# A change to a kernel

A Trainium2 kernel in raw Bass. Each change is traced through the code before it is run; then its result is given, and at the end why.

## The inputs

From the reference program:

~~~python
D_MODEL = 2048
BATCH = 1
SEQ = 256
DEPTH = 1
DEC_BATCH = 1
DEC_SEQ = 64
PAST_LEN = 512
CHUNK = 64
Q_BLOCK = 128
EPS = 1e-6
NEG_INF = -1e30
D_FF = 5632
DA_HEADS = 8
DA_HALF = 64
DA_HEAD_DIM = 2 * DA_HALF
DA_WIDTH = DA_HEADS * DA_HEAD_DIM
MLA_HEADS = 8
Q_LORA = 512
KV_LORA = 256
QK_NOPE = 128
QK_ROPE = 64
QK_HEAD = QK_NOPE + QK_ROPE
V_HEAD = 128
MLA_WIDTH = MLA_HEADS * V_HEAD
MIX_WIDTH = DA_WIDTH + MLA_WIDTH
IN_COLS = 3 * DA_WIDTH + Q_LORA + KV_LORA + QK_ROPE
ROPE_THETA = 10000.0
kernel_name = "hymba_diffattn_mla_macaron_stream"
_drawn_inputs = setup_inputs
def setup_inputs(seed: int = 0) -> dict:
    key = jax.random.key(seed)
    ks = jax.random.split(key, 32)
    f32 = jnp.float32
    L = DEPTH
    def nrm(k, shape, scale=1.0):
        return jax.random.normal(k, shape, f32) * scale
    def gain(k, n):
        return 1.0 + 0.05 * nrm(k, (L, n))
    return {
        "x_prompt": nrm(ks[0], (BATCH, SEQ, D_MODEL)),
        "x_sample": nrm(ks[1], (DEC_BATCH, DEC_SEQ, D_MODEL)),
        "cache_da_k": nrm(ks[2], (L, DEC_BATCH, PAST_LEN, DA_HEADS, DA_HEAD_DIM)),
        "cache_da_v": nrm(ks[3], (L, DEC_BATCH, PAST_LEN, DA_HEADS, DA_HEAD_DIM)),
        "cache_mla_ckv": nrm(ks[4], (L, DEC_BATCH, PAST_LEN, KV_LORA)),
        "cache_mla_krope": nrm(ks[5], (L, DEC_BATCH, PAST_LEN, QK_ROPE)),
        "ffn1_norm": gain(ks[6], D_MODEL),
        "ffn1_w_gate": nrm(ks[7], (L, D_MODEL, D_FF), D_MODEL ** -0.5),
        "ffn1_w_up": nrm(ks[8], (L, D_MODEL, D_FF), D_MODEL ** -0.5),
        "ffn1_w_down": nrm(ks[9], (L, D_FF, D_MODEL), D_FF ** -0.5),
        "mix_norm": gain(ks[10], D_MODEL),
        "w_in": nrm(ks[11], (L, D_MODEL, IN_COLS), D_MODEL ** -0.5),
        "da_lambda_q1": nrm(ks[12], (L, DA_HALF), 0.1),
        "da_lambda_k1": nrm(ks[13], (L, DA_HALF), 0.1),
        "da_lambda_q2": nrm(ks[14], (L, DA_HALF), 0.1),
        "da_lambda_k2": nrm(ks[15], (L, DA_HALF), 0.1),
        "da_subln": gain(ks[16], DA_HEAD_DIM),
        "mla_q_norm": gain(ks[17], Q_LORA),
        "mla_w_uq": nrm(ks[18], (L, Q_LORA, MLA_HEADS * QK_HEAD), Q_LORA ** -0.5),
        "mla_kv_norm": gain(ks[19], KV_LORA),
        "mla_w_ukv": nrm(ks[20], (L, KV_LORA, MLA_HEADS * (QK_NOPE + V_HEAD)), KV_LORA ** -0.5),
        "w_out": nrm(ks[21], (L, MIX_WIDTH, D_MODEL), MIX_WIDTH ** -0.5),
        "ffn2_norm": gain(ks[22], D_MODEL),
        "ffn2_w_gate": nrm(ks[23], (L, D_MODEL, D_FF), D_MODEL ** -0.5),
        "ffn2_w_up": nrm(ks[24], (L, D_MODEL, D_FF), D_MODEL ** -0.5),
        "ffn2_w_down": nrm(ks[25], (L, D_FF, D_MODEL), D_FF ** -0.5),
        "final_norm": 1.0 + 0.05 * nrm(ks[26], (D_MODEL,)),
    }
def setup_inputs(seed=0):
    import zlib
    import numpy as np
    out = dict(_drawn_inputs(seed))
    spreads = {}
    factors = {'cache_mla_krope': 2.711, 'da_lambda_q2': 8.0, 'mla_q_norm': 8.0, 'ffn2_norm': 3.25}
    for name, (base, spread) in spreads.items():
        noise = np.random.default_rng([zlib.crc32(name.encode()), seed]).standard_normal(out[name].shape)
        drawn = base * np.exp(spread * noise) if base else spread * noise
        out[name] = jnp.asarray(drawn.astype(out[name].dtype))
    for name, factor in factors.items():
        out[name] = (out[name] * factor).astype(out[name].dtype)
    return out
~~~

## The kernel

This version passes the check below. Parts that the changes do not touch are left out, as marked.

~~~python
from contextlib import ExitStack
import numpy as np
import concourse.bass as bass
from concourse import mybir
F32 = mybir.dt.float32
F32R = mybir.dt.float32r
ALU = mybir.AluOpType
ACT = mybir.ActivationFunctionType
AX_X = mybir.AxisListType.X
P = 128
D = 2048
KT = D // P
# ... lines 13 to 30 left out
EPS = 1e-6
# ... lines 32 to 51 left out
U_OA2 = U_UQ + 3
U_UKV = (U_OA2 + 2, U_OA2 + 4)
U_OA3 = (U_OA2 + 3, U_OA2 + 5)
U_OB = U_OA2 + 6
U_F2 = U_OB + 8
U_END = U_F2 + FFN_UNITS
GR_Z = FFN_GROUPS
GR_OA = GR_Z + 8
GR_UQ = GR_OA + 2
GR_ROPE = GR_UQ + 3
GR_OA2 = GR_ROPE + 1
GR_OA3 = GR_OA2 + 1
GR_OB = GR_OA3 + 1
GR_F2 = GR_OB + 8
H_STEPS = PARTS - 1 + 4
Z_COLS = [0, 1024, 2048, 512, 1536, 2560, 3072, 3584]
Z_WIDTH = [UC] * 7 + [KVL + ROPE]
Z_TILE = [3, 0, 1, 2]
W_ALL = 15488
X_TOK, S_ROWS, S_LROWS = 0, 11904, 12032
F_GS, F_H, F_SQ, F_ACC, F_V, F_T = 6144, 7424, 8704, 9984, 11264, 11584
D_QT, D_KT, D_VTOK, D_CKT, D_CV, D_P, D_AT, D_P3, D_CST, D_O0 = (
    0, 1280, 2560, 4096, 6144, 8192, 11008, 12032, 12160, 14208)
D_VT, D_KTOK, D_O1, D_QD = D_CST, D_P, D_P, D_CST + 1280
M_QN, M_QR, M_KN, M_WUV, M_VM, M_KR, M_P, M_AT = 0, 2560, 3840, 5120, 7168, 10752, 11584, 12992
M_CQ, M_CKV, M_KRAW, M_SQ, M_V, M_Y, M_T, M_CTOK = 0, 3840, 4480, 4800, 6080, 6400, 6720, 11584
M_QABS, M_QRD = 14400, 14976
M_SQ2, M_CCT, M_CCKV, M_CKR, M_RT = 7168, 8704, 9728, 12608, 13120
M_WUKT, M_OLAT = M_P, M_AT + 768
M_CNEW, M_CTNEW = 8192, 8320
JOB_HB = 9
J_UKT, J_K, J_QABS, J_V = (0, 1), (2, 3, 5, 6), 4, (7, 8)
PW, DPW = 1344, 1408
PH = SEQ + P
# ... lines 86 to 92 stand in the diff
          ffn2_norm, ffn2_gate, ffn2_up, ffn2_down, final_norm, table,
          y_prompt, y_sample, k_prompt, v_prompt, ckv_prompt, kr_prompt,
          k_sample, v_sample, ckv_sample, kr_sample):
    ctx = ExitStack()
    with ctx:
        def sb(name, shape, dt):
            return ctx.enter_context(nc.sbuf_tensor(name, shape, dt))
        def sem(name):
            return ctx.enter_context(nc.semaphore(name))
        xT = sb("xT", [P, KT, T], F32)
        mov_hi = sb("mov_hi", [P, KT, T], F32R)
        mov_lo = sb("mov_lo", [P, KT, T], F32R)
        raw = sb("raw", [P, RAW_SLOTS, UK * UC], F32)
        w_hi = sb("w_hi", [P, SPLIT_SLOTS, UK * UC], F32R)
        w_lo = sb("w_lo", [P, SPLIT_SLOTS, UK * UC], F32R)
        h_hi = sb("h_hi", [P, 2 * NTOK], F32R)
        h_lo = sb("h_lo", [P, 2 * NTOK], F32R)
        work = sb("work", [P, W_ALL], F32)
        tab = sb("tab", [P, C_ALL], F32)
        ones = sb("ones", [P, P], F32)
        gains = sb("gains", [P, G_ALL], F32)
# ... lines 114 to 120 stand in the diff
        ident = tab[:, C_ID:C_ID + P]
        id_in = sem("id_in")
        tab_in = sem("tab_in")
        gains_first = sem("gains_first")
        gains_in = sem("gains_in")
        gains_turned = sem("gains_turned")
        gains_set = sem("gains_set")
        lam_in = sem("lam_in")
        x_first = [sem(f"x_first{t}") for t in range(3)]
        x_in = [sem(f"x_in{q}") for q in range(4)]
        first_in = [sem(f"first_in{k}") for k in range(UK - 1)]
        raw_in = [sem(f"raw_in{i}") for i in range(RAW_SLOTS)]
        ck_in = sem("ck_in")
        cv_in = sem("cv_in")
        cc_in = sem("cc_in")
        wuv_in = sem("wuv_in")
        first_hi = sem("first_hi")
        first_lo = sem("first_lo")
        hi_done = sem("hi_done")
        lo_done = sem("lo_done")
        unit_used = sem("unit_used")
        drained = sem("drained")
        x_padded = sem("x_padded")
        x_turned = sem("x_turned")
        x_copied = sem("x_copied")
        x_hi = sem("x_hi")
        x_lo = sem("x_lo")
        x_sums = sem("x_sums")
        x_mean = sem("x_mean")
        x_root = sem("x_root")
        x_spread = sem("x_spread")
        x_rstd = sem("x_rstd")
        mov_hi_done = sem("mov_hi_done")
        mov_lo_done = sem("mov_lo_done")
# ... lines 155 to 171 left out
        scores_ready = sem("scores_ready")
        biased = sem("biased")
        max_ready = sem("max_ready")
        exp_done = sem("exp_done")
        rows_ready = sem("rows_ready")
        prompt_ready = sem("prompt_ready")
        at_ready = sem("at_ready")
        at_copied = sem("at_copied")
        fill_ready = sem("fill_ready")
        fill_drained = sem("fill_drained")
        pad_zero = sem("pad_zero")
        olat_ready = sem("olat_ready")
        olat_copied = sem("olat_copied")
        o_ready = sem("o_ready")
        o_split = sem("o_split")
        o_copied = sem("o_copied")
        o_hi_done = sem("o_hi_done")
        o_lo_done = sem("o_lo_done")
        lam_sq = sem("lam_sq")
        lam_sum = sem("lam_sum")
        lam_exp = sem("lam_exp")
        lam_ready = sem("lam_ready")
        n_sq = sem("n_sq")
        n_folded = sem("n_folded")
        n_sum = sem("n_sum")
        n_mean = sem("n_mean")
        n_root = sem("n_root")
        n_out = sem("n_out")
        n_hi = sem("n_hi")
        n_lo = sem("n_lo")
        swap_ready = sem("swap_ready")
        roped = sem("roped")
        c_ready = sem("c_ready")
        k_stored = sem("k_stored")
# ... lines 206 to 211 stand in the diff
        acc_ready = sem("acc_ready")
        y_last = sem("y_last")
        y_gained = sem("y_gained")
        sq_folded = sem("sq_folded")
        tok_set = sem("tok_set")
        tok_sum = sem("tok_sum")
        tok_mean = sem("tok_mean")
        tok_root = sem("tok_root")
        tok_rstd = sem("tok_rstd")
        y_turned = sem("y_turned")
        y_even = sem("y_even")
        y_odd = sem("y_odd")
        ones_set = sem("ones_set")
        dve_chain = sem("dve_chain")
        act_chain = sem("act_chain")
        def wk(at, n, rows=slice(0, P)):
            return work[rows, at:at + n]
        def wk3(at, a, b, rows=slice(0, P)):
            return work[rows, at:at + a * b].rearrange("p (a b) -> p a b", a=a)
        def p_at(h):
            return D_P3 if h % HB == HB - 1 else D_P + DPW * (h % 2)
        def x_part(q, t):
            r0, rows = TOK[t]
            cols = slice(UC * q, UC * q + UC)
            return x_prompt[0, r0:r0 + rows, cols] if t < 2 else x_sample[0, :, cols]
        def x_tokens(q, t):
            return wk(X_TOK + t * D + UC * q, UC, slice(0, TOK[t][1]))
        def x_bank(j):
            return 4 + j % 4
        def y_rows(n):
            j, t, r0, rows = Y_JOBS[n]
            return (y_prompt[0, r0:r0 + rows, UC * j:UC * j + UC] if t < 2
                    else y_sample[0, :, UC * j:UC * j + UC])
        def y_tokens(n):
            j, t, r0, rows = Y_JOBS[n]
            return wk(Y_TOK + t * D + UC * j, UC, slice(0, rows))
# ... lines 248 to 295 left out
        def _(sp):
            def load(n, i, src, width=UC):
                if n >= RAW_SLOTS:
                    sp.wait_ge(lo_done, n - RAW_SLOTS + 1 + 12 * i)
                if n - RAW_SLOTS in U_UKV:
                    sp.wait_ge(job_ready, JOB_KV + JOB_HB * U_UKV.index(n - RAW_SLOTS) + J_UKT[1] + 1)
                dst = raw[:, n % RAW_SLOTS, :].rearrange("p (k c) -> p k c", k=UK)[:, :, 0:width]
                sp.dma_start(dst, src).then_inc(raw_in[n % RAW_SLOTS], 16)
            sp.dma_start(tab[:, 0:C_STACK], table[:, 0:C_STACK]).then_inc(id_in, 16)
            def x_load(q):
                for t in range(3):
                    sp.dma_start(x_tokens(q, t), x_part(q, t)).then_inc(x_in[q] if q else x_first[t], 16)
            def ffn_loads(u0, gate, up, down):
                if u0 == 0:
                    x_load(0)
                    for k in range(UK):
                        sp.dma_start(raw[:, 0, UC * k:UC * k + UC], gate[0, P * k:P * k + P, 0:UC]
# ... lines 313 to 321 left out
                if u0 == 0:
                    sp.dma_start(tab[:, C_STACK:C_ALL], table[:, C_STACK:C_ALL]).then_inc(tab_in, 16)
                with sp.Fori(0, PARTS - 1) as i:
# ... lines 325 to 333 left out
            def z_loads(z):
                for q in range(4):
                    n = U_Z + 4 * z + q
                    if z in (3, 6):
                        sp.wait_ge(lo_done, n - RAW_SLOTS + 1)
                        c = Z_COLS[z] + P * Z_TILE[q]
                        sp.dma_start(raw[:, n % RAW_SLOTS, :].rearrange("p (k c) -> p k c", k=KT),
# ... lines 341 to 347 left out
                load(n, 0, block_of(w_out, UC * rows, UC * cols))
            def ukv_load(hb):
                n = U_UKV[hb]
                sp.wait_ge(lo_done, n - RAW_SLOTS + 1)
                sp.dma_start(raw[:, n % RAW_SLOTS, :].rearrange("p (k c) -> p k c", k=2),
                             w_ukv[0, :, 1024 * hb:1024 * hb + 1024].rearrange("(k p) c -> p k c", p=P)
                             ).then_inc(raw_in[n % RAW_SLOTS], 16)
            for c in range(2):
                for q in range(2):
                    out_load(U_OA + 2 * c + q, q, c)
            uq = w_uq[0].rearrange("(k p) (h c) -> p k h c", p=P, c=QKH)
            for j in range(3):
                n = U_UQ + j
                sp.wait_ge(lo_done, n - RAW_SLOTS + 1)
                for k in range(UK):
                    dst = raw[:, n % RAW_SLOTS, UC * k:UC * k + UC]
                    if j == 0:
                        dst = dst.rearrange("p (h c) -> p h c", c=ROPE)
                        src = uq[:, k, :, DH:QKH]
                    else:
                        dst = dst.rearrange("p (h c) -> p h c", c=DH)
                        src = uq[:, k, HB * (j - 1):HB * j, 0:DH]
                    sp.dma_start(dst, src).then_inc(raw_in[n % RAW_SLOTS], 16)
            for q in range(2):
                out_load(U_OA2 + q, q, 2)
            sp.wait_ge(n_out, 4)
            for k in range(2):
                sp.dma_start(wk3(M_WUV + HEADS * DH * k, HEADS, DH),
                             w_ukv[0, P * k:P * k + P, :].rearrange("p (h v c) -> p h v c", v=2, c=DH)[:, :, 1, :]
                             ).then_inc(wuv_in, 16)
            for hb in range(2):
                ukv_load(hb)
                out_load(U_OA3[hb], hb, 3)
            for q in range(2):
# ... lines 382 to 391 stand in the diff
        @block.gpsimd
        def _(pool):
            pool.memset(ones[:, :], 1.0).then_inc(ones_set, 1)
            pool.wait_ge(raw_in[0], 16)
            for c, v in enumerate((lq1, lq2, lk1, lk2)):
                pool.dma_start(wk(S_LROWS, HALF, slice(c, c + 1)), v).then_inc(lam_in, 16)
            for col, g, n in ((G_MIX, mix_norm[0], KT), (G_F2, ffn2_norm[0], KT), (G_FIN, final_norm, KT),
                              (G_SUB, da_subln[0], 1), (G_Q, q_norm[0], 4), (G_KV, kv_norm[0], 2)):
                pool.dma_start(wk(S_ROWS, P, slice(col, col + n)),
                               g.rearrange("(j p) -> j p", p=P)).then_inc(gains_in, 16)
            def add_squares(e):
                for q in range(1, 4):
                    pool.wait_ge(squared, 4 * (e - 1) + q + 1)
                    if 3 * (e - 1) + q - 1 > 0:
                        pool.wait_ge(sq_added, 3 * (e - 1) + q - 1)
                    pool.tensor_tensor(wk(F_ACC, 4 * T), wk(F_ACC, 4 * T), wk(F_SQ, 4 * T),
                                       ALU.add).then_inc(sq_added, 1)
            def scale_gate(f, i):
                pool.wait_ge(silu_done, PARTS * f + 1 + i)
                pool.tensor_tensor(wk3(F_GS, 4, T), wk3(F_GS, 4, T), R4, ALU.mult).then_inc(gate_scaled, 1)
            def store_tokens(at, width, col, dst_prompt, dst_sample, stored):
                for t, (r0, rows) in enumerate(TOK):
                    dst = (dst_prompt[r0:r0 + rows, col:col + width] if t < 2
                           else dst_sample[:, col:col + width])
                    pool.dma_start(dst, wk(at[t], width, slice(0, rows))).then_inc(stored, 16)
            kp = k_prompt[0, 0].rearrange("s h d -> s (h d)")
            ks = k_sample[0, 0].rearrange("s h d -> s (h d)")
            vp = v_prompt[0, 0].rearrange("s h d -> s (h d)")
            vs = v_sample[0, 0].rearrange("s h d -> s (h d)")
            ck = cache_k[0, 0].rearrange("s h d -> s (h d)").rearrange("(k p) c -> p k c", p=P)
            cv = cache_v[0, 0].rearrange("s h d -> s (h d)").rearrange("(k p) c -> p k c", p=P)
            def mix_traffic():
                for hf in range(2):
                    cols = slice(UC * hf, UC * hf + UC)
                    if hf == 0:
                        pool.wait_ge(mov_lo_done, 4)
                    else:
                        pool.wait_ge(n_out, 1)
                    pool.dma_start(wk3(D_CST, 4, UC), ck[:, :, cols]).then_inc(ck_in, 16)
                    pool.dma_start(wk3(D_CV, 4, UC), cv[:, :, cols]).then_inc(cv_in, 16)
                    pool.wait_ge(job_drained, 10 * hf + 3)
                    store_tokens([D_KTOK + UC * t for t in range(3)], UC, UC * hf, kp, ks, k_stored)
                    pool.wait_ge(job_drained, 10 * hf + 7)
                    pool.memset(wk(D_QD, UC), 0.0).then_inc(qd_zero, 1)
                    pool.wait_ge(job_drained, 10 * hf + 10)
                    store_tokens([D_VTOK + UC * t for t in range(3)], UC, UC * hf, vp, vs, v_stored)
                pool.wait_ge(o_copied, 8)
                pool.dma_start(wk3(M_CCKV, 4, KVL),
                             cache_ckv[0, 0].rearrange("(k p) c -> p k c", p=P)).then_inc(cc_in, 16)
                kr_src = cache_kr[0, 0].rearrange("(k p) c -> p k c", p=P)
                for half in range(2):
                    pool.dma_start(wk3(M_CKR, 4, P)[:, :, ROPE * half:ROPE * half + ROPE],
                                 kr_src).then_inc(cc_in, 16)
            for f in range(2):
                scale_gate(f, 0)
                with pool.Fori(0, PARTS - 1) as i:
                    scale_gate(f, i + 1)
                if f == 0:
# ... lines 450 to 455 stand in the diff
                act.wait_ge(raw_in[n % RAW_SLOTS], raw_value(n, i))
                if n >= SPLIT_SLOTS:
                    act.wait_ge(unit_used, n - SPLIT_SLOTS + 1 + 12 * i)
                if cols is None:
                    act.copy(w_hi[:, n % SPLIT_SLOTS, :], raw[:, n % RAW_SLOTS, :]).then_inc(hi_done, 1)
                else:
                    for c, (to, at, w) in enumerate(cols):
                        last = act.copy(unit_cols(w_hi, n % SPLIT_SLOTS, to, w),
                                        unit_cols(raw, n % RAW_SLOTS, at, w))
                    last.then_inc(hi_done, 1)
            def next_hi(s, i=0):
                if s + 1 < U_END:
                    hi(s + 1, i, KV_COLS if U_Z + 28 <= s + 1 < U_Z + 32 else None)
            def moving_hi(e, q, col):
                for j in range(4 * q, 4 * q + 4):
                    last = act.activation(mov_hi[:, j, :], xT[:, j, :], ACT.Copy, scale=gains[:, col + j:col + j + 1])
                last.then_inc(mov_hi_done, 1)
            def square(e, q):
                if q >= 2 and e < 3:
                    act.wait_ge(sq_added, 3 * (e - 1) + q - 1)
                if q == 2 and e == 3:
                    act.wait_ge(sq_folded, 1)
                act.activation(wk(F_ACC if q == 0 else F_SQ, 4 * T),
                               xT[:, 4 * q:4 * q + 4, :].rearrange("p a b -> p (a b)"),
                               ACT.Square).then_inc(squared, 1)
            def root(e):
                act.wait_ge(mean_ready, e)
                act.activation(wk(F_T, T), wk(F_V, T), ACT.Sqrt).then_inc(root_ready, 1)
            def ffn(f, u0, g0):
                def silu(i):
                    act.wait_ge(drained, (g0 + 3 + 6 * (i - 1)) if not isinstance(i, int) else (g0 + 1))
                    act.activation(wk(F_GS, 4 * T), wk(F_GS, 4 * T), ACT.Silu).then_inc(silu_done, 1)
                def split_h(g, i):
                    act.wait_ge(drained, g + 1 + 6 * i)
# ... lines 490 to 551 left out
                def gain(j):
                    return act.activation(xT[:, j, :], xT[:, j, :], ACT.Copy, scale=gains[:, G_FIN + j:G_FIN + j + 1])
# ... lines 554 to 571 left out
                for q in range(4):
                    next_hi(u0 + FFN_UNITS - 4 + q)
                    if f == 1 and q == 0:
                        act.wait_ge(tok_set, 1)
                        act.activation(tok[:, 11:12], tok[:, 10:11], ACT.Sqrt)
# ... lines 577 to 593 left out
            def x_tile_hi(j):
                act.wait_ge(x_turned, j + 1)
                act.activation(mov_hi[:, j, :], ps[:, x_bank(j), 0:T], ACT.Copy,
                               scale=gains[:, G_F1 + j:G_F1 + j + 1]).then_inc(x_hi, 1)
# ... lines 598 to 604 left out
            def sum_x(t):
# ... lines 606 to 612 left out
                act.activation(wk(F_SQ, D, slice(0, rows)), wk(X_TOK + t * D, D, slice(0, rows)), ACT.Square,
                               accum_out=xs[0:rows, t:t + 1]).then_inc(x_sums, 1)
            def x_roots():
                act.wait_ge(x_mean, 1)
                act.activation(xs[:, 3:6], xs[:, 0:3], ACT.Sqrt).then_inc(x_root, 1)
            act.wait_ge(tok_set, 1)
            act.activation(tok[:, 11:12], tok[:, 10:11], ACT.Copy, scale=tok[:, 9:10])
# ... lines 620 to 649 left out
            def exps(c, src, p, scale):
                act.wait_ge(max_ready, c + 1)
                st = stat[:, c % 2, :]
                for k, (a, w) in enumerate(SEGS):
                    last = act.activation(wk(p + a, w), src(a, w), ACT.Exp, bias=st[:, 5 + k:6 + k],
                                          scale=scale, accum_out=st[:, 10 + k:11 + k])
                last.then_inc(exp_done, 1)
            def norm_root(k, v, y, n):
                act.wait_ge(n_mean, k)
                act.activation(wk(y, n), wk(v, n), ACT.Sqrt).then_inc(n_root, 1)
# ... lines 660 to 768 left out
            for hb in range(2):
                jk, c0 = JOB_KV + JOB_HB * hb, HEADS + 2 * hb
                def drain_k(hh):
                    n = jk + J_K[hh]
                    drain_job(n, wk(M_KN + SEQ * hh, SEQ), ps[:, job_bank(n), 0:SEQ])
                def drain_v(t):
                    n = jk + J_V[t]
                    drain_job(n, wk(M_VM + UC * t, UC), ps[:, job_bank(n), :])
                for a in range(2):
                    drain_job(jk + J_UKT[a], wk(M_WUKT + UC * a, UC), ps[:, job_bank(jk + J_UKT[a]), :])
                if hb == 0:
                    act.activation(tok[:, 11:12], tok[:, 10:11], ACT.Exp)
                else:
                    mla_o_hi(c0 - 1)
                drain_k(0)
                drain_k(1)
                drain_job(jk + J_QABS, wk(M_QABS, UC), ps[:, job_bank(jk + J_QABS), :])
                next_hi(U_UKV[hb])
                drain_k(2)
                drain_k(3)
                mla_exps(c0)
                drain_v(0)
                drain_v(1)
                mla_copy(c0)
                mla_exps(c0 + 1)
                next_hi(U_UKV[hb] + 1)
                olat_copy(c0)
                mla_o_hi(c0)
                mla_copy(c0 + 1)
                olat_copy(c0 + 1)
            next_hi(U_OB)
            mla_o_hi(HEADS + 3)
            next_hi(U_OB + 1)
            next_hi(U_OB + 2)
            next_hi(U_OB + 3)
            for q in range(4):
                next_hi(U_OB + 4 + q)
# ... lines 806 to 822 stand in the diff
            def link(ins):
                chain[0] += 1
                ins.then_inc(dve_chain, 1)
                dve.wait_ge(dve_chain, chain[0])
            def lo(n, i=0, cols=None):
                dve.wait_ge(hi_done, n + 1 + 12 * i)
                if cols is None:
                    dve.tensor_tensor(w_lo[:, n % SPLIT_SLOTS, :], raw[:, n % RAW_SLOTS, :],
                                      w_hi[:, n % SPLIT_SLOTS, :].bitcast(F32), ALU.subtract).then_inc(lo_done, 1)
                else:
                    for to, at, w in cols:
                        last = dve.tensor_tensor(unit_cols(w_lo, n % SPLIT_SLOTS, to, w),
                                                 unit_cols(raw, n % RAW_SLOTS, at, w),
                                                 unit_cols(w_hi, n % SPLIT_SLOTS, to, w).bitcast(F32), ALU.subtract)
                    last.then_inc(lo_done, 1)
            def next_lo(s, i=0):
                if s + 1 < U_END:
                    lo(s + 1, i, KV_COLS if U_Z + 28 <= s + 1 < U_Z + 32 else None)
            def moving_lo(e, q, col):
                dve.wait_ge(mov_hi_done, 4 * (e - 1) + q + 1)
                for j in range(4 * q, 4 * q + 4):
                    last = dve.scalar_tensor_tensor(mov_lo[:, j, :], xT[:, j, :], gains[:, col + j:col + j + 1],
                                                    mov_hi[:, j, :].bitcast(F32), ALU.mult, ALU.subtract)
                last.then_inc(mov_lo_done, 1)
            def newton(v, y, a, n):
                v, y, a = wk(v, n), wk(y, n), wk(a, n)
                link(dve.tensor_tensor(a, y, y, ALU.mult))
                link(dve.scalar_tensor_tensor(a, a, -0.5, v, ALU.mult, ALU.mult))
                return y, a
            def norm_mean(e, bank):
                dve.wait_ge(sq_added, 3 * (e - 1) + 3)
                link(dve.tensor_tensor(wk(F_ACC, 2 * T), wk(F_ACC, 2 * T), wk(F_ACC + 2 * T, 2 * T), ALU.add))
                dve.tensor_tensor(wk(F_ACC, T), wk(F_ACC, T), wk(F_ACC + T, T), ALU.add).then_inc(norm_folded, 1)
                dve.wait_ge(sum_ready, e)
                dve.tensor_scalar(wk(F_V, T), ps[:, bank, 0:T], 1.0 / D, EPS, ALU.mult, ALU.add).then_inc(mean_ready, 1)
            def norm_rest(e):
                dve.wait_ge(root_ready, e)
                link(dve.reciprocal(wk(F_T, T), wk(F_T, T)))
                y, a = newton(F_V, F_T, F_SQ, T)
                dve.scalar_tensor_tensor(rstd[:, :], a, 1.5, y, ALU.add, ALU.mult).then_inc(rstd_ready, 1)
                dve.wait_ge(rstd_ready, e)
            def ffn(f, u0, g0):
# ... lines 865 to 880 left out
                def drain_down(s, i, g, q):
                    dve.wait_ge(unit_used, s + 1 + 12 * i)
                    dve.scalar_tensor_tensor(xT[:, 4 * q:4 * q + 4, :], bank4(g), 0.5, xT[:, 4 * q:4 * q + 4, :],
                                             ALU.mult, ALU.add).then_inc(drained, 1)
# ... lines 885 to 964 left out
                    tail_steps(u0 + FFN_UNITS - 1, g0 + FFN_GROUPS - 1)
            def fold(to, src, n):
                return dve.tensor_tensor(wk(to, n), wk(to, n), wk(src, n), ALU.add)
            def first_folds():
                dve.wait_ge(squared, 10)
                fold(F_ACC, F_SQ, 4 * T).then_inc(sq_folded, 1)
                dve.wait_ge(sq_folded, 1)
                link(fold(F_ACC, F_ACC + 2 * T, 2 * T))
                link(fold(F_ACC, F_ACC + T, T))
            def tail_steps(s, g):
                def drain_last(m):
                    if m < 3:
                        dve.wait_ge(down_tile, m + 1)
                    else:
                        dve.wait_ge(unit_used, s + 1)
                    dve.scalar_tensor_tensor(xT[:, 12 + m, :], bank4(g)[:, m, :], 0.5, xT[:, 12 + m, :],
                                             ALU.mult, ALU.add).then_inc(y_tile, 1)
                drain_last(0)
                drain_last(1)
                dve.wait_ge(squared, 11)
                link(fold(F_SQ, F_SQ + 2 * T, 2 * T))
                link(fold(F_SQ, F_SQ + T, T))
                drain_last(2)
                link(fold(F_ACC, F_SQ, T))
                dve.wait_ge(sq_tile, 1)
                link(fold(F_ACC, last_sq(0), T))
                dve.wait_ge(sq_tile, 2)
                fold(F_ACC, last_sq(1), T).then_inc(acc_ready, 1)
                drain_last(3)
                for m in range(4):
                    dve.wait_ge(sq_tile, m + 1)
                    last = dve.tensor_scalar(xT[:, 12 + m, :], xT[:, 12 + m, :], gains[:, G_FIN + 12 + m:G_FIN + 13 + m],
                                             None, ALU.mult)
# ... lines 998 to 1004 stand in the diff
                                         mov_hi[:, j, :].bitcast(F32), ALU.mult, ALU.subtract).then_inc(x_lo, 1)
            def copy_x(j):
                dve.tensor_copy(xT[:, j, :], ps[:, x_bank(j), 0:T]).then_inc(x_copied, 1)
            def first_part_lo(n, k):
                dve.wait_ge(first_hi if k < UK - 1 else hi_done, 3 * n + k + 1 if k < UK - 1 else n + 1)
                cols = slice(UC * k, UC * k + UC)
                dve.tensor_tensor(w_lo[:, n % SPLIT_SLOTS, cols], raw[:, n, cols],
                                  w_hi[:, n % SPLIT_SLOTS, cols].bitcast(F32), ALU.subtract).then_inc(first_lo if k < UK - 1 else lo_done, 1)
            def x_norm():
                dve.wait_ge(x_sums, 3)
                dve.tensor_scalar(xs[:, 0:3], xs[:, 0:3], 1.0 / D, EPS, ALU.mult, ALU.add).then_inc(x_mean, 1)
                dve.wait_ge(x_root, 1)
                y, a, v = xs[:, 3:6], xs[:, 6:9], xs[:, 0:3]
                link(dve.reciprocal(y, y))
                link(dve.tensor_tensor(a, y, y, ALU.mult))
                link(dve.tensor_tensor(a, a, v, ALU.mult))
                link(dve.tensor_scalar(a, a, -0.5, 1.5, ALU.mult, ALU.add))
                link(dve.tensor_tensor(a, a, y, ALU.mult))
                dve.wait_ge(ones_set, 1)
                for t, (r0, rows) in enumerate(TOK):
                    last = dve.tensor_scalar(wk(F_ACC + P * t, P, slice(0, rows)), ones[0:rows, :],
                                             xs[0:rows, 6 + t:7 + t], None, ALU.mult)
                last.then_inc(x_rstd, 1)
            def x_spread_out():
                dve.wait_ge(x_spread, 1)
                dve.tensor_copy(rstd[:, :], ps[:, 4, 0:T]).then_inc(x_rstd, 1)
                dve.wait_ge(gains_turned, 3)
                dve.tensor_copy(gains[:, KT:G_ALL], ps[:, 5, KT:G_ALL]).then_inc(gains_set, 1)
                dve.tensor_copy(lamin[:, 0:4], ps[0:HALF, 6, 0:4]).then_inc(gains_set, 1)
                dve.wait_ge(gains_set, 3)
                dve.wait_ge(x_rstd, 2)
            dve.wait_ge(gains_turned, 1)
            dve.tensor_copy(gains[:, 0:KT], ps[:, 0, 0:KT]).then_inc(gains_set, 1)
# ... lines 1038 to 1072 left out
            def inverse_sums(c):
                dve.wait_ge(exp_done, c + 1)
                st = stat[:, c % 2, :]
                link(dve.reciprocal(st[:, 15:20], st[:, 10:15]))
                return st
            def maxes(c, prompt, sample, scale):
# ... lines 1079 to 1081 left out
                link(dve.tensor_reduce(st[:, 4:5], sample, AX_X, ALU.max))
                dve.tensor_scalar(st[:, 5:10], st[:, 0:5], -scale, None, ALU.mult).then_inc(max_ready, 1)
            def bias_and_max(h):
# ... lines 1085 to 1093 left out
                dve.scalar_tensor_tensor(wk3(p, 2, PH), over(tab[:, C_DIST:C_DIST + PH], 2), -SLOPES[h],
                                         ps[:, b:b + 2, 0:PH], ALU.mult, ALU.add)
                dve.scalar_tensor_tensor(wk(p + 768, PAST), tab[:, C_DISTS:C_DISTS + PAST], -SLOPES[h],
                                         ps[:, b + 2, :], ALU.mult, ALU.add)
                dve.scalar_tensor_tensor(wk(p + 768 + PAST, DEC), tab[:, C_DISTS + PAST:C_DISTS + KEYS], -SLOPES[h],
                                         ps[:, b, PH:PH + DEC], ALU.mult, ALU.add).then_inc(biased, 1)
# ... lines 1100 to 1105 left out
            def da_norm(hf, j):
                if j == 1:
                    dve.wait_ge(n_sum, hf + 1)
                    dve.tensor_scalar(wk3(D_CKT, 4, T), ps[:, 4 * hf:4 * hf + 4, 0:T], 1.0 / DH, EPS, ALU.mult,
                                      ALU.add).then_inc(n_mean, 1)
                if j in (2, 3):
                    dve.wait_ge(n_root, hf + 1)
                    y = wk(D_CV + 2 * T * (j - 2), 2 * T)
                    link(dve.reciprocal(y, y))
                if j == 4:
                    newton(D_CKT, D_CV, D_KT, 4 * T)
                if j == 5:
                    y, a = wk(D_CV, 4 * T), wk(D_KT, 4 * T)
                    link(dve.scalar_tensor_tensor(y, a, 1.5, y, ALU.add, ALU.mult))
                    dve.scalar_tensor_tensor(wk(D_O1 if hf else D_O0, 4 * T), wk(D_QT, 4 * T),
                                             gains[:, G_SUB:G_SUB + 1], y, ALU.mult, ALU.mult).then_inc(n_out, 1)
            for hf in range(2):
                z_steps(3 * hf)
                if hf == 0:
# ... lines 1125 to 1128 left out
                    link(dve.memset(lam[:, 5:10], 1.0))
                z_steps(3 * hf + 1, D_QT)
                z_drain(3 * hf + 1, D_KT)
                if hf == 0:
                    dve.wait_ge(lam_exp, 1)
                    link(dve.scalar_tensor_tensor(lam[:, 6:7], lam[:, 1:2], LAM_INIT, lam[:, 0:1],
                                                  ALU.subtract, ALU.subtract))
                    dve.tensor_copy(lam[:, 8:9], lam[:, 6:7])
                    link(dve.tensor_copy(lam[64:128, 9:10], lam[64:128, 6:7]))
                z_steps(3 * hf + 2)
                z_drain(3 * hf + 2, D_VT)
                def da_combine(h):
                    st = inverse_sums(h)
                    link(dve.tensor_tensor(st[:, 15:20], st[:, 15:20], lam[:, 5:10], ALU.mult))
# ... lines 1143 to 1146 left out
                    link(ins)
                    for at, w, k in rows:
                        ins = dve.scalar_tensor_tensor(wk(p + at, w), wk(p + PH + at, w), st[:, k + 1:k + 2],
                                                       wk(p + at, w), ALU.mult, ALU.add)
# ... lines 1151 to 1153 left out
                def copy_o(h):
# ... lines 1155 to 1159 left out
                    dve.tensor_tensor(wk(at + SEQ, DEC), wk(at + SEQ, DEC), o[:, SEQ + DEC:SEQ + 2 * DEC],
                                      ALU.add).then_inc(o_copied, 1)
# ... lines 1162 to 1180 left out
            def latent_fold(k, at, tiles):
                dve.wait_ge(n_sq, k)
                if tiles == 4:
                    link(dve.tensor_tensor(wk(at, 2 * T), wk(at, 2 * T), wk(at + 2 * T, 2 * T), ALU.add))
                dve.tensor_tensor(wk(at, T), wk(at, T), wk(at + T, T), ALU.add).then_inc(n_folded, 1)
            def latent_mean(k, bank, tiles):
                dve.wait_ge(n_sum, k)
                dve.tensor_scalar(wk(M_V, T), ps[:, bank, 0:T], 1.0 / (P * tiles), EPS, ALU.mult,
                                  ALU.add).then_inc(n_mean, 1)
            def latent_root(k):
                dve.wait_ge(n_root, k)
                link(dve.reciprocal(wk(M_Y, T), wk(M_Y, T)))
                y, a = newton(M_V, M_Y, M_T, T)
                link(dve.scalar_tensor_tensor(y, a, 1.5, y, ALU.add, ALU.mult))
# ... lines 1195 to 1206 left out
            def drain_out(s, g, c):
                dve.wait_ge(unit_used, s + 1)
                dve.tensor_tensor(xT[:, 4 * c:4 * c + 4, :], bank4(g), xT[:, 4 * c:4 * c + 4, :],
                                  ALU.add).then_inc(drained, 1)
# ... lines 1211 to 1220 left out
            link(dve.tensor_tensor(wk(M_RT + T, T), ps[:, 6, 0:T], sin, ALU.mult))
            dve.tensor_tensor(wk(M_KR, T), wk(M_RT, T), wk(M_RT + T, T), ALU.add).then_inc(roped, 1)
# ... lines 1223 to 1240 left out
            link(dve.memset(wk(M_QRD, 4 * P), 0.0))
            dve.wait_ge(swap_ready, 2)
            dve.tensor_tensor(wk3(M_RT, 4, T), bank4(GR_ROPE), over(sin, 4), ALU.mult).then_inc(drained, 1)
            link(dve.tensor_tensor(wk3(M_QR, 4, T), wk3(M_QR, 4, T), over(cos, 4), ALU.mult))
            dve.wait_ge(drained, GR_ROPE + 1)
            link(dve.tensor_tensor(wk(M_QR, 4 * T), wk(M_QR, 4 * T), wk(M_RT, 4 * T), ALU.add))
# ... lines 1247 to 1257 left out
            def mask_and_max(c):
                dve.wait_ge(scores_ready, c + 1)
                b = pair_half((c - HEADS) // 2)
                for end in (SEQ, PH):
                    hidden = ps[0:64, b:b + 2, end - 64:end]
                    ins = dve.tensor_scalar(hidden, hidden, NEG, None, ALU.add)
                link(ins)
# ... lines 1265 to 1267 left out
                dve.wait_ge(at_ready, c)
                for k, (a, w) in enumerate(SEGS):
                    ins = dve.tensor_scalar(wk(M_P + a, w), wk(M_P + a, w), st[:, 15 + k:16 + k], None, ALU.mult)
                ins.then_inc(rows_ready, 1)
            def drain_fill(k):
                dve.wait_ge(fill_ready, k + 1)
                x = xT[:, 12 + k % 4, :]
                dve.tensor_tensor(x, ps[:, fill_bank(k), 0:T], x, ALU.add).then_inc(
                    fill_drained if k < 7 else drained, 1)
            def mla_o_lo(c):
                dve.wait_ge(o_hi_done, c - HEADS + 3)
                j, b = 2 * c - HEADS, turned_half(c)
                dve.tensor_tensor(mov_lo[:, j:j + 2, :], ps[:, b:b + 2, 0:T], mov_hi[:, j:j + 2, :].bitcast(F32),
                                  ALU.subtract).then_inc(o_lo_done, 1)
            for hb in range(2):
                c0 = HEADS + 2 * hb
                if hb == 1:
                    mla_o_lo(c0 - 1)
                next_lo(U_UKV[hb])
                mask_and_max(c0)
                mla_scale(c0)
                drain_fill(4 * hb)
                mask_and_max(c0 + 1)
                drain_fill(4 * hb + 1)
                mla_scale(c0 + 1)
                next_lo(U_UKV[hb] + 1)
                drain_fill(4 * hb + 2)
                mla_o_lo(c0)
                drain_fill(4 * hb + 3)
            for j in range(8):
                next_lo(U_OB + j)
                if j == 0:
                    mla_o_lo(HEADS + 3)
                if j >= 6:
# ... lines 1302 to 1314 stand in the diff
            for n, (j, t, r0, rows) in enumerate(Y_JOBS):
                if n % 2 == 1:
                    dve.wait_ge(y_turned, n + 1)
                    dve.tensor_scalar(y_tokens(n), ps[0:rows, y_bank(n), :],
                                      tok[0:rows, 6 + t:7 + t], None, ALU.mult).then_inc(y_odd, 1)
        @block.tensor
        def _(pe):
            def triple(out, w, x, first, last):
                pe.matmul(out, w[0], x[0], start=first, stop=False)
                pe.matmul(out, w[0], x[1], start=False, stop=False)
                return pe.matmul(out, w[1], x[0], start=False, stop=last)
            def unit(n, i, g, gi, moving, first, last, tiles=4, tile_ready=None, frees=False, between=None,
                     tile_done=None):
                if n > 3:
                    pe.wait_ge(lo_done, n + 1 + 12 * i)
                if first and g >= 2:
                    pe.wait_ge(drained, half_free(g) + gi)
                out = bank4(g)
                order = ([(m, k) for m in range(tiles) for k in range(UK)] if tile_ready is None else
                         [(m, k) for k in range(UK) for m in range(tiles)])
                for at, (m, k) in enumerate(order):
                    if tile_ready is not None and m == 0:
                        tile_ready(k)
                    if between is not None and at in between:
                        between[at]()
                    c = UC * k + P * m
                    w = (w_hi[:, n % SPLIT_SLOTS, c:c + P], w_lo[:, n % SPLIT_SLOTS, c:c + P])
                    ins = triple(out[:, m, :], w, moving(k), first and k == 0, last and k == UK - 1)
                    if frees and m == 0 and k == 0:
                        ins.then_inc(unit_used, 1)
                    if tile_done is not None and m < tiles - 1 and k == UK - 1:
                        ins.then_inc(tile_done, 1)
                ins.then_inc(unit_used, 1)
            def mov(q):
# ... lines 1349 to 1410 left out
            def turn_tile(j, t):
                r0 = TOK[t][0]
                return pe.transpose(ps[:, x_bank(j), r0:r0 + P], wk(X_TOK + t * D + P * j, P), ident)
# ... lines 1414 to 1781 left out
            def y_job(n):
                j, t, r0, rows = Y_JOBS[n]
                if n >= 7:
                    pe.wait_ge(y_odd if n % 2 == 0 else y_even, (n - 7) // 2 + 1)
# ... lines 1786 to 1799 left out
            token_sums(last_sq(3), False, True).then_inc(tok_sum, 1)
# ... lines 1801 to 1828 left out
_OUTS = [(1, SEQ, D), (1, DEC, D),
# ... lines 1830 to 1842 left out
~~~

## The check

Each version is built for the chip and then run in the instruction-level simulator with its race detector on. The run must end, and the outputs must be finite and agree with the reference within bounds. A version can fail by a data race, a semaphore race, a deadlock, NaN or inf, wrong values, a read of memory that it has not written, or a refusal by the build. The simulator fills memory that was never written with NaN and refuses most reads of bytes that still belong to an earlier tile.

## Change 1, to the kernel above

~~~diff
--- before.py
+++ after.py
@@ -86,7 +86,6 @@
 SEGS = [(0, SEQ), (PH, SEQ), (SEQ, P), (PH + SEQ, P), (2 * PH, KEYS)]
 KV_COLS = [(0, 0, KVL + ROPE), (KVL + ROPE, KVL, ROPE)]
 Y_TOK = 0
-Y_FIRST = 8
 def build(nc, x_prompt, x_sample, cache_k, cache_v, cache_ckv, cache_kr,
           ffn1_norm, ffn1_gate, ffn1_up, ffn1_down, mix_norm, w_in,
           lq1, lk1, lq2, lk2, da_subln, q_norm, w_uq, kv_norm, w_ukv, w_out,
@@ -114,7 +113,7 @@
         rstd = sb("rstd", [P, T], F32)
         lamin = sb("lamin", [HALF, 6], F32)
         lam = sb("lam", [P, 10], F32)
-        tok = sb("tok", [P, 12], F32)
+        tok = sb("tok", [P, 13], F32)
         xs = sb("xs", [P, 12], F32)
         stat = sb("stat", [P, 2, 20], F32)
         ps = ctx.enter_context(nc.psum_tensor("ps", [P, 8, 512], F32))
@@ -206,6 +205,7 @@
         v_stored = sem("v_stored")
         ctok_stored = sem("ctok_stored")
         y_stored = sem("y_stored")
+        y_stored_odd = sem("y_stored_odd")
         down_tile = sem("down_tile")
         y_tile = sem("y_tile")
         sq_tile = sem("sq_tile")
@@ -382,10 +382,11 @@
                 for c in range(4):
                     out_load(U_OB + 4 * q + c, 2 + q, c)
             ffn_loads(U_F2, ffn2_gate, ffn2_up, ffn2_down)
-            for n in range(Y_FIRST):
-                sp.wait_ge(y_odd if n % 2 else y_even, n // 2 + 1)
+            for n in range(0, 12, 2):
+                sp.wait_ge(y_even, n // 2 + 1)
                 sp.dma_start(y_rows(n), y_tokens(n)).then_inc(y_stored, 16)
-            sp.wait_ge(y_stored, 16 * 12)
+            sp.wait_ge(y_stored, 16 * 6)
+            sp.wait_ge(y_stored_odd, 16 * 6)
             sp.wait_ge(k_stored, 16 * 6)
             sp.wait_ge(v_stored, 16 * 6)
             sp.wait_ge(ctok_stored, 16 * 6)
@@ -450,6 +451,9 @@
                     add_squares(1)
                     mix_traffic()
                     add_squares(2)
+            for n in range(1, 12, 2):
+                pool.wait_ge(y_odd, n // 2 + 1)
+                pool.dma_start(y_rows(n), y_tokens(n)).then_inc(y_stored_odd, 16)
         @block.scalar
         def _(act):
             def hi(n, i=0, cols=None):
@@ -806,17 +810,14 @@
                 if q > 0:
                     out_steps(q - 1)
             ffn(1, U_F2, GR_F2)
-            act.wait_ge(tok_mean, 1)
-            act.activation(tok[:, 3:6], tok[:, 0:3], ACT.Sqrt).then_inc(tok_root, 1)
+            act.wait_ge(tok_sum, 1)
+            act.activation(tok[:, 3:6], ps[:, 3, 0:3 * P:P], ACT.Sqrt, scale=1.0 / D, bias=tok[:, 12:13]).then_inc(tok_root, 1)
             act.wait_ge(tok_rstd, 1)
             for n, (j, t, r0, rows) in enumerate(Y_JOBS):
                 if n % 2 == 0:
                     act.wait_ge(y_turned, n + 1)
                     act.activation(y_tokens(n), ps[0:rows, y_bank(n), :], ACT.Copy,
                                    scale=tok[0:rows, 6 + t:7 + t]).then_inc(y_even, 1)
-            for n in range(Y_FIRST, 12):
-                act.wait_ge(y_odd if n % 2 else y_even, n // 2 + 1)
-                act.dma_start(y_rows(n), y_tokens(n)).then_inc(y_stored, 16)
         @block.vector
         def _(dve):
             chain = [0]
@@ -998,7 +999,8 @@
                 last.then_inc(y_last, 1)
             dve.memset(wk(X_TOK + 2 * D, D, slice(DEC, P)), 0.0).then_inc(x_padded, 1)
             dve.memset(xs[:, :], 1.0)
-            dve.memset(tok[:, :], 1.0).then_inc(tok_set, 1)
+            dve.memset(tok[:, 12:13], EPS)
+            dve.memset(tok[:, 0:12], 1.0).then_inc(tok_set, 1)
             def x_tile_lo(j):
                 dve.wait_ge(x_hi, j + 1)
                 dve.scalar_tensor_tensor(mov_lo[:, j, :], ps[:, x_bank(j), 0:T], gains[:, G_F1 + j:G_F1 + j + 1],
@@ -1302,13 +1304,13 @@
                     moving_lo(2, j - 6, G_F2)
                 drain_out(U_OB + j, GR_OB + j, j % 4)
             ffn(1, U_F2, GR_F2)
-            dve.wait_ge(tok_sum, 1)
-            dve.tensor_scalar(tok[:, 0:3], ps[:, 3, 0:3 * P:P], 1.0 / D, EPS, ALU.mult, ALU.add).then_inc(tok_mean, 1)
-            dve.wait_ge(tok_mean, 1)
             dve.wait_ge(tok_root, 1)
             y, a, v = tok[:, 3:6], tok[:, 6:9], tok[:, 0:3]
-            link(dve.reciprocal(y, y))
+            dve.reciprocal(y, y).then_inc(tok_mean, 1)
+            dve.tensor_scalar(v, ps[:, 3, 0:3 * P:P], 1.0 / D, EPS, ALU.mult, ALU.add).then_inc(tok_mean, 1)
+            dve.wait_ge(tok_mean, 1)
             link(dve.tensor_tensor(a, y, y, ALU.mult))
+            dve.wait_ge(tok_mean, 2)
             link(dve.scalar_tensor_tensor(a, a, -0.5, v, ALU.mult, ALU.mult))
             dve.scalar_tensor_tensor(a, a, 1.5, y, ALU.add, ALU.mult).then_inc(tok_rstd, 1)
             dve.wait_ge(tok_rstd, 1)
~~~

### Trace

1. Hunks in order.
 - `Y_FIRST = 8` is deleted.
 - `tok` grows from `[P, 12]` to `[P, 13]`, 4 bytes per partition.
 - A new semaphore `y_stored_odd` is added.
 - SP's store loop takes only even n of 12, and its final wait is split into `y_stored` 96 and `y_stored_odd` 96.
 - Pool gains a tail loop storing odd n.
 - ACT's `tok_mean` wait becomes a `tok_sum` wait. Its Sqrt reads PSUM bank 3 with `scale=1.0 / D` and `bias=tok[:, 12:13]`. Its store loop goes.
 - DVE's early memset is split into column 12 (EPS) and columns 0 to 11.
 - DVE's tail drops its `tok_sum` wait, takes the reciprocal first, then computes `v` from bank 3, with `tok_mean` raised twice.

2. `Y_FIRST`. Its two printed uses, SP's `range(Y_FIRST)` and ACT's `range(Y_FIRST, 12)`, both go. The left-out lines are not shown to use it. Nothing printed still names it.

3. Even stores. SP runs n = 0, 2, 4, 6, 8, 10 and waits `y_even` at 1, 2, 3, 4, 5, 6. ACT raises `y_even` for the same n, once each, after writing `y_tokens(n)`. At n = 4 the wait is 3, which is the third increment, that of n = 4. At n = 10 the wait is 6, the last. The increments come from one engine in order; the Trainium skill's PSUM page calls the ScalarE and VectorE queues strict FIFO, with engine-attached updates firing on instruction completion. Six DMAs raise `y_stored` to 96, the value waited on.

4. Odd stores. Is the Pool loop inside `for f in range(2)`? Its indentation matches that `for`, so it runs once, after both FFN passes. It takes n = 1, 3, 5, 7, 9, 11 and waits `y_odd` at 1 to 6. DVE raises `y_odd` for n % 2 == 1, once each: n = 1 gives 1, n = 7 gives 4, n = 11 gives 6. Six DMAs raise `y_stored_odd` to 96, and SP waits 96. Each store semaphore now has a single issuing queue, and only the full count is waited on. The DMAs are plain fp32 SBUF to DRAM copies, legal from Pool. The sources and destinations are those of `y_rows` and `y_tokens`, so only the queue differs.

5. Can these waits form a cycle? Pool waits only on DVE's `y_odd`. DVE's odd jobs wait on `y_turned` from PE. PE's `y_job` waits on `y_odd` or `y_even`, raised by the compute engines, not by the stores. For n = 7 the printed wait is `y_even` at 1 (job 0); for n = 8 it is `y_odd` at 1 (job 1); for n = 11 it is `y_even` at 3 (job 4). No store feeds back, and SP waits last. No cycle arises here.

6. The EPS column. Who writes `tok[:, 12:13]` before the bias read? `dve.memset(tok[:, 12:13], EPS)` has no increment; the next memset carries `tok_set`. Does `tok_set` cover the first memset? Both are VectorE instructions in one FIFO queue, and the increment fires on completion of the second, so the first has written. The same form, several writes with the increment on the last, is how `last.then_inc(lo_done, 1)` works in `lo`. ACT executes `act.wait_ge(tok_set, 1)` early, at the `tok[:, 11:12]` warm-up, long before the final Sqrt. The ranges 0:12 and 12:13 are disjoint, so no later fill overwrites EPS. Columns 9, 10 and 11 still receive 1.0.

7. The new Sqrt. `ps[:, 3, 0:3 * P:P]` picks columns 0, 128, 256, three elements, matching `tok[:, 3:6]`. ScalarE may read fp32 PSUM. The bias is a `[P, 1]` fp32 SBUF operand and the scale an immediate, the form `exps` already has. The Trainium skill's ScalarE page gives `func(scale * in + bias)`, so the result is sqrt(sum / D + EPS), the former value. All 128 partitions of those three columns were previously read by DVE's `tensor_scalar`, so the same bytes were written. Their producer is `token_sums(...).then_inc(tok_sum, 1)` on PE, and ACT waits on it.

8. DVE without its `tok_sum` wait. DVE waits `tok_root` 1, which ACT raises on completing a Sqrt that itself followed `tok_sum` 1. The PE writes to bank 3 therefore precede DVE's read by that chain. The chain also orders ACT's write of `tok[:, 3:6]` before the in-place reciprocal.

9. Bank conflict on bank 3. ACT's read and DVE's read: DVE starts after `tok_root`, on completion of ACT's read, so the two do not overlap. ACT now reads without waiting for DVE. Could DVE still be in bank 3 from the tail? Its last group read is `drain_last(3)` and ACT's squares wait on those tiles, with the last square, `last_sq(3)`, feeding the final `token_sums`; so those reads precede `tok_sum`. The later gain multiplies in `tail_steps` touch only `xT` and `gains`.

10. PE against the later DVE read of bank 3. DVE's read now follows the Sqrt, so a transpose into bank 3 after `tok_sum` would have a longer window. The bodies of `y_bank` and the order of `y_job` calls are left out. What is printed is a rotation of seven: job n waits for job n - 7. Seven of eight banks in rotation leaves one aside. The old code's DVE read was itself ordered only after `tok_sum`, and no printed `tok_mean` wait exists on PE. A PE wait on `tok_mean` would now be met by the reciprocal rather than the PSUM read, but none is printed. The spare bank fits bank 3, though the lines that would settle it are not shown. This stays the one residual doubt.

11. The two `tok_mean` increments. Reciprocal raises it to 1, `tensor_scalar` to 2. Can `dve.wait_ge(tok_mean, 1)` be met by the second while the reciprocal is unfinished? Both are issued by the same strict-FIFO engine, so the first increment belongs to the reciprocal. The y drains use such counts too: successive `y_tile` increments sit back to back in `drain_last(0)` and `drain_last(1)`. After 1, `a = y * y` reads a finished reciprocal. After 2, `v` is finished, read by the `-0.5` step. ACT's old wait on `tok_mean` is gone, so no stale reader sees the changed meaning in printed code.

12. Data hazards on `v` and `a`. `tok[:, 0:3]` is no longer read by ACT, so overwriting it late meets no reader; its earlier fill precedes through `tok_set`, ACT, `tok_root`. `a` is linked after the multiply and after the `-0.5` step; the last instruction raises `tok_rstd`, awaited by DVE and ACT before use. The arithmetic is a * (-0.5) * v, + 1.5, times y: one Newton step, unchanged.

13. Deadlock over the tail: PE raises `tok_sum`, ACT raises `tok_root`, DVE raises `tok_mean` twice and then `tok_rstd`, ACT and DVE run their jobs. Each wait has an earlier source. Growth of 4 bytes and one semaphore is small; the space total cannot be formed since slot counts are left out.

14. Weighing. The riskiest new access is DVE's later read of bank 3 beside PE's transposes; the `tok_root` chain orders it after the sums and ACT, and the seven-job rotation points to bank 3 staying clear. The unwaited EPS memset closes at `tok_set`. No fault follows from the printed lines, so the forecast is that the version passes.

Verdict before the run: it passes the check (chance of passing: 88 in 100).

### Result

The version passed the check. It also gave the right result on a Trainium2 chip.

## Why change 1 passed

A near version failed with a data race:

~~~text
PsumBankConflict: PSUM bank conflict (core 0): Activation READ(ps) and the earlier DVE READ(ps) both use PSUM bank 3, partitions 0-31, and nothing orders them: the earlier instruction is DVE instruction #936 and engine Activation is only synchronized with DVE instructions through #931.
Prior Instruction I-2476 : DVE TensorScalarPtr wait:S[tok_sum]>=1 out=[dt.float32@tok_set:[[13, 128], [1, 3]]] in=[dt.float32@ps_set+1536:[[4096, 128], [128, 3]], 0.00048828125, 0.000001] op0=AluOpType.mult reverse0=False op1=AluOpType.add reverse1=False apply_transpose=False is_tensor_scalar_addr=False is_scalar_tensor_tensor=False is_tensor_tensor_scan=False negate_second_output=False  update:S[tok_mean]++1
[cut]
~~~

From that version to this one:

~~~diff
--- before.py
+++ after.py
@@ -206,4 +206,5 @@
         ctok_stored = sem("ctok_stored")
         y_stored = sem("y_stored")
+        y_stored_odd = sem("y_stored_odd")
         down_tile = sem("down_tile")
         y_tile = sem("y_tile")
@@ -385,5 +386,6 @@
                 sp.wait_ge(y_even, n // 2 + 1)
                 sp.dma_start(y_rows(n), y_tokens(n)).then_inc(y_stored, 16)
-            sp.wait_ge(y_stored, 16 * 12)
+            sp.wait_ge(y_stored, 16 * 6)
+            sp.wait_ge(y_stored_odd, 16 * 6)
             sp.wait_ge(k_stored, 16 * 6)
             sp.wait_ge(v_stored, 16 * 6)
@@ -452,5 +454,5 @@
             for n in range(1, 12, 2):
                 pool.wait_ge(y_odd, n // 2 + 1)
-                pool.dma_start(y_rows(n), y_tokens(n)).then_inc(y_stored, 16)
+                pool.dma_start(y_rows(n), y_tokens(n)).then_inc(y_stored_odd, 16)
         @block.scalar
         def _(act):
@@ -1303,11 +1305,11 @@
                 drain_out(U_OB + j, GR_OB + j, j % 4)
             ffn(1, U_F2, GR_F2)
-            dve.wait_ge(tok_sum, 1)
-            dve.tensor_scalar(tok[:, 0:3], ps[:, 3, 0:3 * P:P], 1.0 / D, EPS, ALU.mult, ALU.add).then_inc(tok_mean, 1)
-            dve.wait_ge(tok_mean, 1)
             dve.wait_ge(tok_root, 1)
             y, a, v = tok[:, 3:6], tok[:, 6:9], tok[:, 0:3]
-            link(dve.reciprocal(y, y))
+            dve.reciprocal(y, y).then_inc(tok_mean, 1)
+            dve.tensor_scalar(v, ps[:, 3, 0:3 * P:P], 1.0 / D, EPS, ALU.mult, ALU.add).then_inc(tok_mean, 1)
+            dve.wait_ge(tok_mean, 1)
             link(dve.tensor_tensor(a, y, y, ALU.mult))
+            dve.wait_ge(tok_mean, 2)
             link(dve.scalar_tensor_tensor(a, a, -0.5, v, ALU.mult, ALU.mult))
             dve.scalar_tensor_tensor(a, a, 1.5, y, ALU.add, ALU.mult).then_inc(tok_rstd, 1)
~~~

The place most easily broken is PSUM bank 3, which both ScalarE and VectorE now read for the final norm. ACT runs `act.wait_ge(tok_sum, 1)` and then its Sqrt over `ps[:, 3, 0:3 * P:P]`. DVE's read of the same columns into `v` stands after `dve.wait_ge(tok_root, 1)`, and ACT raises `tok_root` when that Sqrt completes. The two reads therefore have an order.

The near version kept `dve.wait_ge(tok_sum, 1)` and put the `tensor_scalar` directly after it, so both engines were released by the same PE increment. Its message names that pair: Activation READ(ps) against DVE READ(ps), bank 3, partitions 0-31, the DVE instruction carrying `wait:S[tok_sum]>=1` and `update:S[tok_mean]++1`. ACT no longer waited on `tok_mean`, so nothing ordered them.

The rule comes from the message, and the Trainium skill's PSUM page agrees: two engines on one bank and quadrant collide, reads against reads included.

The other differing hunks split the store semaphore so that each is raised by one queue's six DMAs; the message says nothing about them, and what that part alone would do is not run. The EPS column is covered by `tok_set`, raised by the later memset on the same DVE queue and awaited early by ACT.

The trace in hindsight. The forecast was right, and for the right cause. Steps 8 and 9 decided it: DVE waits for `tok_root`, raised on completion of ACT's bank 3 read. Step 6's order for the EPS memset and step 4's counts of 96 agree with the code.

Step 11's comparison "The y drains use such counts too" is not supported by the printed lines: `drain_last` does raise `y_tile` once per tile, but each call first waits on `down_tile` or `unit_used`, and no wait on `y_tile` is printed. The step's argument about `tok_mean` does not need it.

Step 10 rested on left-out lines: "seven of eight banks" leaving bank 3 aside was a guess from n - 7. The pass settles for the checker that no later PE write conflicts with DVE's read there. The chip's correct result is not a proof of order.

To carry over. When a change lets ScalarE and VectorE both read one PSUM bank after the same TensorE semaphore, check that one read waits for the other's completion, since two reads of a bank and quadrant also collide.
